# A change to a kernel

A Trainium2 kernel in raw Bass. Each change is traced through the code before it is run; then its result is given, and at the end why.

## The inputs

From the reference program:

~~~python
D_MODEL = 1024
BATCH = 1
SEQ = 512
DEPTH = 2
CHUNK = 64
D_MIX = D_MODEL
N_Q_HEADS = 8
N_KV_HEADS = 2
HEAD_DIM = 64
D_ATTN = N_Q_HEADS * HEAD_DIM
D_KV = N_KV_HEADS * HEAD_DIM
WINDOW = 128
WINDOW_CHUNKS = WINDOW // CHUNK
D_CONV = D_MIX // 4
CONV_WIDTH = 31
D_SC = D_MIX // 4
SC_WIDTH = 3
N_IN = D_ATTN + 2 * D_KV + 2 * D_CONV + 3 * D_SC
D_FF = 2816
RMS_EPS = 1e-6
LN_EPS = 1e-5
NEG_INF = -1e30
kernel_name = "hybrid_conformer_shortconv_swa_sink_encoder"
_drawn_inputs = setup_inputs
def setup_inputs(seed: int = 0) -> dict:
    key = jax.random.key(seed)
    ks = jax.random.split(key, 16)
    nrm = jax.random.normal
    f32 = jnp.float32
    x = nrm(ks[0], (BATCH, SEQ, D_MODEL), f32)
    g_norm = 1.0 + 0.02 * nrm(ks[1], (DEPTH, 3, D_MODEL), f32)
    w_ff_gate = nrm(ks[2], (DEPTH, 2, D_MODEL, D_FF), f32) * D_MODEL ** -0.5
    w_ff_up = nrm(ks[3], (DEPTH, 2, D_MODEL, D_FF), f32) * D_MODEL ** -0.5
    w_ff_down = nrm(ks[4], (DEPTH, 2, D_FF, D_MODEL), f32) * D_FF ** -0.5
    w_in = nrm(ks[5], (DEPTH, D_MODEL, N_IN), f32) * D_MODEL ** -0.5
    w_dw31 = nrm(ks[6], (DEPTH, CONV_WIDTH, D_CONV), f32) * CONV_WIDTH ** -0.5
    b_dw31 = 0.02 * nrm(ks[7], (DEPTH, D_CONV), f32)
    g_ln_conv = 1.0 + 0.02 * nrm(ks[8], (DEPTH, D_CONV), f32)
    b_ln_conv = 0.02 * nrm(ks[9], (DEPTH, D_CONV), f32)
    w_sc3 = nrm(ks[10], (DEPTH, SC_WIDTH, D_SC), f32) * SC_WIDTH ** -0.5
    sinks = 0.5 * nrm(ks[11], (DEPTH, N_Q_HEADS), f32)
    g_grp = 1.0 + 0.02 * nrm(ks[12], (DEPTH, D_MIX), f32)
    w_out = nrm(ks[13], (DEPTH, D_MIX, D_MODEL), f32) * D_MIX ** -0.5
    g_final = 1.0 + 0.02 * nrm(ks[14], (D_MODEL,), f32)
    return {"x": x, "g_norm": g_norm, "w_ff_gate": w_ff_gate, "w_ff_up": w_ff_up,
            "w_ff_down": w_ff_down, "w_in": w_in, "w_dw31": w_dw31, "b_dw31": b_dw31,
            "g_ln_conv": g_ln_conv, "b_ln_conv": b_ln_conv, "w_sc3": w_sc3, "sinks": sinks,
            "g_grp": g_grp, "w_out": w_out, "g_final": g_final}
def setup_inputs(seed=0):
    import zlib
    import numpy as np
    out = dict(_drawn_inputs(seed))
    spreads = {}
    factors = {'g_ln_conv': 4.74, 'b_ln_conv': 4.794, 'sinks': 8.0, 'g_grp': 2.827, 'g_final': 2.886}
    for name, (base, spread) in spreads.items():
        noise = np.random.default_rng([zlib.crc32(name.encode()), seed]).standard_normal(out[name].shape)
        drawn = base * np.exp(spread * noise) if base else spread * noise
        out[name] = __import__('jax').numpy.asarray(drawn.astype(out[name].dtype))
    for name, factor in factors.items():
        out[name] = (out[name] * factor).astype(out[name].dtype)
    return out
~~~

## The kernel

This version passes the check below. Parts that the changes do not touch are left out, as marked.

~~~python
from contextlib import ExitStack
import concourse.bass as bass
from concourse import mybir
F32 = mybir.dt.float32
F32R = mybir.dt.float32r
ALU = mybir.AluOpType
ACT = mybir.ActivationFunctionType
AX = mybir.AxisListType
P = 128
RMS_EPS = 1e-6
LN_EPS = 1e-5
CHUNK = 64
HEADS, KV_HEADS, HEAD_DIM = 8, 2, 64
RAW = 2
RING = 4
def encoder_trunk(nc, x_in, g_norm, w_gate, w_up, w_down, w_in, w_dw31, b_dw31, g_ln, b_ln, w_sc3,
                  sinks, g_grp, w_out, g_final, out):
    _, T, D = x_in.shape
    L, _, _, FF = w_gate.shape
    N_IN = w_in.shape[2]
    KD = D // P
    FT = FF // P
    HALF = FT // 2
    NT = T // P
    UT = N_IN // P
    TAPS = w_dw31.shape[1]
    SC_TAPS = w_sc3.shape[1]
    D_ATTN = HEADS * HEAD_DIM
    D_CONV = w_dw31.shape[2]
    CT = D_CONV // P
    assert (KD, NT, UT, CT) == (8, 4, 16, 2) and T == 512 and FT % 2 == 0 and D_ATTN == 4 * P
    CA, CG, UK, UV, UQ, SB, SC, SX = [0, 2], [1, 3], 4, 5, 6, 10, 12, 14
# ... lines 33 to 35 left out
    GATE_UP, DOWN, W_IN, W_OUT = 0, 2 * FT, 2 * FT + 2 * KD, 2 * FT + 2 * KD + UT
    FFN = [0, W_OUT + KD]
    UNITS = FFN[1] + 2 * FT + 2 * KD
    PROJ = [0, 2 * FT, 2 * FT + UT]
    PROJS = PROJ[2] + 2 * FT
    RES = [0, KD, 2 * KD]
    RESES = 3 * KD
    NORM_FFN0, NORM_MIX, NORM_ATTN, NORM_FFN1 = range(4)
    NORMS = 4
    NORM_LN, NORM_CONV, NORM_SC = range(3)
    NORMS_B = 3
    PAIRS = T // (2 * CHUNK)
    TAP_BLOCKS = [6, 6, 6, 4, 4, 4]
    assert sum(TAP_BLOCKS) == TAPS - 1
    C_NORM = 0
    C_GRP = C_NORM + 3 * L * KD + KD
    C_BDW = C_GRP + L * KD
    C_GLN = C_BDW + L * CT
    C_BLN = C_GLN + L * CT
# ... lines 55 to 58 left out
    with ExitStack() as ctx:
        def sb(name, shape, dt=F32):
            return ctx.enter_context(nc.sbuf_tensor(name, shape, dt))
        def sem(name):
            return ctx.enter_context(nc.semaphore(name))
# ... lines 64 to 68 left out
        wl = sb("wl", [P, RING, HALF, P], F32R)
        sq = sb("sq", [P, 2, T])
        acc = sb("acc", [P, T])
# ... lines 72 to 77 stand in the diff
        ones = sb("ones", [P, P])
        rstd_b = sb("rstd_b", [P, T])
        sink = sb("sink", [P, L * KV_HEADS * 4])
# ... lines 81 to 95 left out
        uq = u[:, UQ:UQ + 4, :].rearrange("p j t -> p (j t)").rearrange("p (n j q) -> p n j q", j=4, q=CHUNK)
# ... lines 97 to 112 left out
        ynat = at("ynat", [P, NT, D])
        bank = [ctx.enter_context(nc.psum_tensor(f"bank{i}", [P, T], F32)) for i in range(8)]
        RES_BANK, STAT, SCORES, PROBS_T, HEADS_OUT = 4, 6, 2, 4, 7
        raw_landed = [sem(f"raw_landed{i}") for i in range(RAW)]
        in_landed = [sem(f"in_landed{i}") for i in range(NT)]
# ... lines 118 to 124 left out
        xh_ready = sem("xh_ready")
        xl_ready = sem("xl_ready")
# ... lines 127 to 134 stand in the diff
        prod_ready = sem("prod_ready")
        acth_ready = sem("acth_ready")
# ... lines 137 to 139 left out
        par_t = sem("par_t")
        in_t = sem("in_t")
# ... lines 142 to 147 stand in the diff
        ln_ready = sem("ln_ready")
        silu_conv = sem("silu_conv")
# ... lines 150 to 158 stand in the diff
        v_t = sem("v_t")
        v_ready = sem("v_ready")
# ... lines 161 to 166 left out
        o_ready = sem("o_ready")
        o_read = sem("o_read")
        sqa_ready = sem("sqa_ready")
        sqa_sum = sem("sqa_sum")
        passed = sem("passed")
        y_t = sem("y_t")
# ... lines 173 to 178 stand in the diff
        up_v = w_up.rearrange("l j (k p) f -> l j p k f", p=P)
        down_v = w_down.rearrange("l j (h k p) c -> l j h p k c", p=P, h=2)
# ... lines 181 to 186 left out
        GROUP_TILES = [[4, 5], [6, 7], [0, 1, 2, 3]]
        @block.sync
        def _(sp):
# ... lines 190 to 280 left out
        def _(act):
# ... lines 282 to 301 left out
            def split(l, n, tiles):
                n, s, landed = n
                act.wait_ge(raw_landed[s % 2], landed)
                act.wait_ge(unit_done, l * UNITS + n + 1)
                nc.scalar.copy(wh[:, s % RING, 0:tiles, :], raw[:, s % RAW, 0:tiles, :]).then_inc(hi_ready, 1)
            def unit(l, n):
                return n, n, l * PER_SLOT[n % 2] + 16 * (n // 2 + 1) + extra(n)
            def loop_unit(l, n0, i, k):
                return n0 + 4 * i + k, k, l * PER_SLOT[k % 2] + 16 * (n0 // 2 + k // 2 + 1) + extra(n0 + k) + 32 * i
            def scaled_x(count, d, column):
                cnt, first = count
                act.wait_ge(x_ready, cnt + 1)
                nc.scalar.activation(xh[:, d, :], x[:, d, :], ACT.Copy, scale=column).then_inc(xh_ready, 1)
                squares(first, x[:, d, :])
            def squares(s, src, shaped=lambda ap: ap):
                n, parity, skip = s
                if not skip:
# ... lines 319 to 327 stand in the diff
                return uq[:, :, t - UQ, :] if UQ <= t < UQ + 4 else u[:, t, :]
            act.wait_ge(par_t, 2)
            nc.scalar.copy(par[:, :], bank[STAT][:, 0:N_PAR])
            nc.scalar.copy(dw[:, :], bank[STAT][:, P:P + N_DW]).then_inc(const_ready, 1)
# ... lines 332 to 334 left out
            def ffn(l, j, last_tiles, last_ahead):
                base = FFN[j]
                def hidden(f, a, b):
# ... lines 338 to 340 left out
                    for n, tiles in (a, b):
                        split(l, n, tiles)
                    act.wait_ge(prod_ready, F + 1)
# ... lines 344 to 350 stand in the diff
                    for h in range(2):
                        hidden(2 * i + h, *[(loop_unit(l, base + 4, i, 2 * h + k), KD) for k in range(2)])
# ... lines 353 to 371 left out
                for h in range(2):
                    s, xd = residual(KD - 2 + h, None)
                    squares((s, h, False), xd)
                    for n in last_ahead[h]:
                        split(l, unit(l, n), last_tiles)
            with nc.scalar.Fori(0, L) as l:
# ... lines 378 to 390 stand in the diff
                    if p:
                        act.wait_ge(probsT_ready, 2 * (l * PAIRS + p))
                    for kv in range(2):
                        for g in range(4):
                            keys = CHUNK if p == 0 and g < 2 else P
                            i = 4 * kv + g
                            nc.scalar.activation(probs[:, kv, g, 0:keys], bank[SCORES + kv][:, g * P:g * P + keys],
                                                 ACT.Exp, bias=soft[:, S_NEG, p, i:i + 1], scale=HEAD_DIM ** -0.5,
                                                 accum_out=soft[:, S_SUM, p, i:i + 1])
                    nc.scalar.activation(soft[:, S_ES, p, :], soft[:, S_SINK, p, :], ACT.Exp).then_inc(exp_ready, 1)
                def copy_probsT(p):
                    for kv in range(2):
                        act.wait_ge(probsT_ready, 2 * (l * PAIRS + p) + kv + 1)
                        if p:
                            act.wait_ge(o_ready, l * PAIRS + p)
                        nc.scalar.copy(probsT[:, kv, :, :].rearrange("p g q -> p (g q)"), bank[PROBS_T + kv][:, :])\
                            .then_inc(probsT_read, 1)
                def heads_squares(p):
                    act.wait_ge(o_read, l * PAIRS + p + 1)
                    if p:
                        act.wait_ge(sqa_sum, 3 * (l * PAIRS + p))
                    nc.scalar.activation(gate[:, :], uq[:, 2 * p:2 * p + 2, :, :].rearrange("p c j q -> p (c j q)"),
                                         ACT.Square).then_inc(sqa_ready, 1)
                def squares_b(norm, c, src):
                    if norm:
                        act.wait_ge(statb_ready, l * NORMS_B + norm)
# ... lines 417 to 425 stand in the diff
                        nc.scalar.copy(chunked(yh[:, y0 + i, :], t), tile(t)).then_inc(yh_ready, 1)
                for b in range(2):
                    act.wait_ge(v_t, 2 * l + b + 1)
# ... lines 429 to 447 stand in the diff
                    nc.scalar.activation(u[:, CA[c], :], u[:, CA[c], :], ACT.Silu,
                                         bias=par[:, bass.ds(l * CT + C_BLN + c, 1)],
                                         scale=par[:, bass.ds(l * CT + C_GLN + c, 1)]).then_inc(silu_conv, 1)
# ... lines 451 to 472 stand in the diff
                        for d in range(d0, d0 + n):
                            r = KD + l * RESES + RES[1] + d
                            act.wait_ge(x_ready, r + 1)
                            apart(act)
                            nc.scalar.activation(xh[:, d, :], x[:, d, :], ACT.Copy,
                                                 scale=par[:, bass.ds(l * 3 * KD + C_NORM + 2 * KD + d, 1)])\
                                .then_inc(xh_ready, 1)
                            if d < 2:
                                act.wait_ge(statb_ready, l * NORMS_B + NORMS_B)
                                nc.scalar.activation(sq[:, d % 2, :], x[:, d, :], ACT.Square).then_inc(sq_ready, 1)
                            else:
# ... lines 484 to 495 stand in the diff
            dve.sem_inc(lo_ready, RAW)
            dve.sem_inc(proj_read, 4)
            def split(l, n, s, tiles):
                dve.wait_ge(hi_ready, l * UNITS + n + 1)
                nc.vector.tensor_tensor(wl[:, s % RING, 0:tiles, :], raw[:, s % RAW, 0:tiles, :],
                                        wh[:, s % RING, 0:tiles, :].bitcast(F32), ALU.subtract)\
                    .then_inc(lo_ready, 1)
            def low_x(cnt, d, column):
                xd, hd, ld = (t[:, d, :] if isinstance(d, int) else t[:, bass.ds(d, 1), :].rearrange("p a t -> p (a t)")
                              for t in (x, xh, xl))
# ... lines 506 to 522 stand in the diff
            for d in range(KD):
                low_x(d, d, par[:, C_NORM + d:C_NORM + d + 1])
            dve.wait_ge(par_landed, 16 * PAR_LOADS)
            for h in range(2):
                src = sinknat[64 * h:64 * h + 64, :].rearrange("p (c r s) -> p c r s", r=2, s=2)[:, :, :, h]
                to = sink[64 * h:64 * h + 64, :].rearrange("p (c n r) -> p c n r", n=2, r=2)
                for n in range(2):
                    nc.vector.tensor_copy(to[:, :, n, :], src).then_inc(sinks_ready, 1)
            def ffn(l, j, last_tiles, last_ahead):
                base = FFN[j]
                def hidden(f, ahead):
# ... lines 534 to 542 left out
                    nc.vector.tensor_tensor(prod[:, :], bank[b + 1][:, :], rstd[:, :], ALU.mult).then_inc(proj_read, 2)
# ... lines 544 to 547 left out
                    nc.vector.tensor_tensor(prod[:, :], gate[:, :], prod[:, :], ALU.mult).then_inc(prod_ready, 1)
                    dve.wait_ge(acth_ready, F + 1)
# ... lines 550 to 556 stand in the diff
                    for h in range(2):
                        hidden(2 * i + h, ([(4 * i + base + 4 + 2 * h + k, 2 * h + k, KD) for k in range(2)], h))
                for h in range(2):
                    hidden(FT - 2 + h, ([(base + DOWN + 2 * h + k, 2 * h + k, HALF) for k in range(2)], h))
                def residual(d, h):
                    r = l * RESES + RES[2 * j] + d
                    dve.wait_ge(unit_done, l * UNITS + base + DOWN + 2 * d + RING + 2)
                    xd = x[:, bass.ds(d, 1), :].rearrange("p a t -> p (a t)")
                    nc.vector.scalar_tensor_tensor(out=xd, in0=bank[RES_BANK + h][:, :], scalar=0.5, in1=xd,
                                                   op0=ALU.mult, op1=ALU.add).then_inc(x_ready, 1)
                    low_x(KD + r, d, par[:, bass.ds(l * 3 * KD + C_NORM + (2 * j + 1) * KD + d, 1)])
                with nc.vector.Fori(0, KD // 2 - 1) as i:
                    for h in range(2):
                        residual(2 * i + h, h)
                        for k in range(2):
                            split(l, 4 * i + base + DOWN + 4 + 2 * h + k, 2 * h + k, HALF)
                for h in range(2):
# ... lines 574 to 585 stand in the diff
                    inst.then_inc(vec_step, 1)
                def steps_done(back=0):
                    dve.wait_ge(vec_step, l * VEC_STEPS + own[0] - back)
                def take(i):
                    dve.wait_ge(unit_done, l * UNITS + W_IN + i + 1 + RING)
                    b = i % 4 if i < SB else i % 2
                    if UQ <= i < UQ + 4:
                        nc.vector.tensor_tensor(uq[:, :, i - UQ, :], chunked(bank[b][:, :], i), chunked(rstd[:, :], i),
                                                ALU.mult).then_inc(proj_read, 1)
                    else:
                        nc.vector.tensor_tensor(u[:, i, :], bank[b][:, :], rstd[:, :], ALU.mult).then_inc(proj_read, 1)
                def taken(i):
                    dve.wait_ge(proj_read, l * PROJS + PROJ[1] + i + 1 + 4)
                def chunked(ap, t):
                    return ap.rearrange("p (n q) -> p n q", q=CHUNK) if UQ <= t < UQ + 4 else ap
# ... lines 601 to 614 stand in the diff
                        sc = bank[SCORES + kv][:, :].rearrange("p (g k) -> p g k", k=P)
# ... lines 616 to 629 left out
                def normalise(p):
                    dve.wait_ge(exp_ready, l * PAIRS + p + 1)
                    step(nc.vector.tensor_tensor(soft[:, S_DEN, p, :], soft[:, S_SUM, p, :], soft[:, S_ES, p, :],
                                                 ALU.add))
                    steps_done()
                    step(nc.vector.reciprocal(soft[:, S_R, p, :], soft[:, S_DEN, p, :]))
                    steps_done()
                    for i in range(8):
# ... lines 638 to 655 stand in the diff
                                                       scalar=par[:, bass.ds(l * KD + C_GRP + y0 + i, 1)],
                                                       in1=chunked(r[:, :], t), op0=ALU.mult, op1=ALU.mult)\
                            .then_inc(y_ready, 1)
                def low_y(tiles, y0, ready0):
                    for i, t in enumerate(tiles):
                        dve.wait_ge(yh_ready, l * KD + ready0 + i + 1)
                        nc.vector.tensor_tensor(chunked(yl[:, y0 + i, :], t), tile(t),
                                                chunked(yh[:, y0 + i, :].bitcast(F32), t), ALU.subtract)\
                            .then_inc(yl_ready, 1)
                def short_conv(c):
                    step(nc.vector.tensor_tensor(cx[:, c, SC_TAPS - 1:SC_TAPS - 1 + T], u[:, SC + c, :],
                                                 u[:, SX + c, :], ALU.mult))
                    for t in range(SC_TAPS):
                        steps_done()
                        w = par[:, bass.ds(l * SC_TAPS * CT + C_SC3 + CT * t + c, 1)]
                        if t == 0:
                            step(nc.vector.tensor_scalar(u[:, SC + c, :], cx[:, c, 0:T], w, None, ALU.mult))
                        else:
                            step(nc.vector.scalar_tensor_tensor(out=u[:, SC + c, :], in0=cx[:, c, t:t + T], scalar=w,
                                                                in1=u[:, SC + c, :], op0=ALU.mult, op1=ALU.add))
                    steps_done()
                    nc.vector.tensor_tensor(u[:, SB + c, :], u[:, SB + c, :], u[:, SC + c, :], ALU.mult)\
                        .then_inc(sc_ready, 1)
                for m in range(CT):
                    for k in range(2):
                        take(2 * m + k)
                    for k in range(2):
                        split(l, W_IN + 4 + 2 * m + k, 2 * m + k, KD)
                    dve.wait_ge(sig_ready, l * CT + m + 1)
# ... lines 685 to 750 stand in the diff
                for i, (g, d0, n) in enumerate(WO):
                    if g == ATTN_G:
                        dve.wait_ge(unit_done, l * UNITS + W_OUT + i + 1 + RING)
                        for d in range(d0, d0 + n):
                            nc.vector.tensor_tensor(x[:, d, :], bank[d][:, :], x[:, d, :], ALU.add).then_inc(x_ready, 1)
                        for d in range(d0, d0 + n):
                            low_x(KD + l * RESES + RES[1] + d, d,
                                  par[:, bass.ds(l * 3 * KD + C_NORM + 2 * KD + d, 1)])
                    split(l, W_OUT + 4 + i, i % 4, KD)
                ffn(l, 1, None, [(), ()])
# ... lines 761 to 771 stand in the diff
            pe.sem_inc(unit_done, RING)
            pe.wait_ge(const_ready, 2)
            pe.wait_ge(par_landed, 16 * PAR_LOADS)
            nc.tensor.transpose(bank[STAT][:, 0:N_PAR], parnat[0:N_PAR, :], ident[0:N_PAR, 0:N_PAR]).then_inc(par_t, 1)
            nc.tensor.transpose(bank[STAT][:, P:P + N_DW], dwnat[0:N_DW, :], ident[0:N_DW, 0:N_DW]).then_inc(par_t, 1)
            for d in range(KD):
                if d >= 2:
                    pe.wait_ge(x_ready, d - 1)
                for t in range(NT):
                    if d == 0:
                        pe.wait_ge(in_landed[t], 16)
                    mm = nc.tensor.transpose(bank[RES_BANK + d % 2][:, t * P:(t + 1) * P],
                                             xnat[:, t, d * P:(d + 1) * P], ident[:, :])
                mm.then_inc(in_t, 1)
# ... lines 786 to 789 left out
            def projection(l, n, s, b, reads, done):
                pe.wait_ge(lo_ready, l * UNITS + n + 1 + RAW)
                pe.wait_ge(proj_read, reads)
                for k in range(KD):
# ... lines 794 to 811 stand in the diff
                        pair(l, 4 * i + base + 2 * h, 4 * i + q0 + 2 * h, h, done)
                with nc.tensor.Fori(0, KD // 2) as i:
                    for h in range(2):
# ... lines 815 to 817 left out
                        for k in range(2):
                            s = 2 * h + k
                            pe.wait_ge(lo_ready, l * UNITS + 2 * d + base + DOWN + k + 1 + RAW)
                            for t in range(HALF):
                                f = k * HALF + t
                                pe.wait_ge(actl_ready, (2 * l + j) * FT + f + 1)
                                mm = tile_product(bank[RES_BANK + h][:, :], s, t, acth[:, f, :], actl[:, f, :],
                                                  f == 0, f == FT - 1)
                            mm.then_inc(unit_done, 1)
            with nc.tensor.Fori(0, L) as l:
                ffn(l, 0)
                done = l * RESES + KD
                def take_in(i):
# ... lines 831 to 840 stand in the diff
                    for kv in range(2):
                        rows = slice(64 * kv, 64 * kv + 64)
                        for c in range(2):
# ... lines 844 to 846 left out
                            for pr in range(2):
                                g = (2 * c + pr) * P
                                mm = nc.tensor.matmul(
# ... lines 850 to 864 left out
                def heads(p):
                    if p:
                        pe.wait_ge(o_read, l * PAIRS + p)
                    for kv in range(2):
                        pe.wait_ge(probsT_read, 2 * (l * PAIRS + p) + kv + 1)
                        apart(pe)
                        for c in range(2):
                            n = 2 * p + c
                            K = CHUNK if n == 0 else P
                            mm = nc.tensor.matmul(bank[HEADS_OUT][64 * kv:64 * kv + 64, c * 256:(c + 1) * 256],
                                                  vtok[0:K, n, 64 * kv:64 * kv + 64],
                                                  probsT[0:K, kv, 2 * c:2 * c + 2, :], start=True, stop=True)
                    mm.then_inc(o_ready, 1)
                def project_y(i):
                    g, d0, n = WO[i]
                    tiles = GROUP_TILES[g]
                    pe.wait_ge(lo_ready, l * UNITS + W_OUT + i + 1 + RAW)
                    for dd in range(n):
                        for k, y in enumerate(tiles):
                            pe.wait_ge(yl_ready, l * KD + (0, 2, 4)[g] + k + 1)
                            mm = tile_product(bank[d0 + dd][:, :], i % RING, k * n + dd, yh[:, y, :], yl[:, y, :],
# ... lines 886 to 894 stand in the diff
                    for i in range(4):
                        t0 = max(0, (4 * b + i - 1) * CHUNK)
                        mm = nc.tensor.transpose(bank[PROBS_T + b][:, i * P:(i + 1) * P], u[:, UV, t0:t0 + P],
# ... lines 898 to 935 stand in the diff
            def tokens(t):
                for h in range(2):
                    if t >= 2:
                        pe.wait_ge(y_read[h], t - 1)
                    for k in range(4):
                        pe.wait_ge(y_scaled, 4 * h + k + 1)
                        mm = nc.tensor.transpose(bank[2 * (t % 2) + h][:, k * P:(k + 1) * P],
                                                 yT[:, 4 * h + k, t * P:(t + 1) * P], ident[:, :])
# ... lines 944 to 957 stand in the diff
def kernel(**inputs):
# ... lines 959 to 973 left out
~~~

## The check

Each version is built for the chip and then run in the instruction-level simulator with its race detector on. The run must end, and the outputs must be finite and agree with the reference within bounds. A version can fail by a data race, a semaphore race, a deadlock, NaN or inf, wrong values, a read of memory that it has not written, or a refusal by the build. The simulator fills memory that was never written with NaN and refuses most reads of bytes that still belong to an earlier tile.

## Change 1, to the kernel above

~~~diff
--- before.py
+++ after.py
@@ -72,6 +72,7 @@
         rstd = sb("rstd", [P, T])
         gate = sb("gate", [P, T])
         prod = sb("prod", [P, T])
+        small = sb("small", [P, 2, 2, NT])
         par = sb("par", [P, N_PAR])
         dw = sb("dw", [P, N_DW])
         ident = sb("ident", [P, P])
@@ -127,8 +128,10 @@
         sq_ready = sem("sq_ready")
         acc_ready = sem("acc_ready")
         stat_ready = sem("stat_ready")
-        var_ready = sem("var_ready")
         root_ready = sem("root_ready")
+        inv_ready = sem("inv_ready")
+        diag_ready = sem("diag_ready")
+        spread_ready = sem("spread_ready")
         rstd_ready = sem("rstd_ready")
         gate_ready = sem("gate_ready")
         silu_ready = sem("silu_ready")
@@ -142,6 +145,8 @@
         sinks_ready = sem("sinks_ready")
         sig_ready = sem("sig_ready")
         pads_zero = sem("pads_zero")
+        gated = sem("gated")
+        first_tap = sem("first_tap")
         conv_step = sem("conv_step")
         vec_step = sem("vec_step")
         mean_ready = sem("mean_ready")
@@ -150,9 +155,13 @@
         sc_ready = sem("sc_ready")
         sqb_ready = sem("sqb_ready")
         statb_ready = sem("statb_ready")
-        varb_ready = sem("varb_ready")
         rootb_ready = sem("rootb_ready")
+        invb_ready = sem("invb_ready")
+        diagb_ready = sem("diagb_ready")
+        spreadb_ready = sem("spreadb_ready")
         rstdb_ready = sem("rstdb_ready")
+        NORM_A = (stat_ready, root_ready, inv_ready, diag_ready, spread_ready, rstd_ready, rstd, 0)
+        NORM_B = (statb_ready, rootb_ready, invb_ready, diagb_ready, spreadb_ready, rstdb_ready, rstd_b, 1)
         y_ready = sem("y_ready")
         yh_ready = sem("yh_ready")
         yl_ready = sem("yl_ready")
@@ -173,6 +182,7 @@
         y_scaled = sem("y_scaled")
         y_read = [sem("y_read_scalar"), sem("y_read_vector")]
         block = ctx.enter_context(nc.Block())
+        eps_of = {RMS_EPS: RMS_EPS, LN_EPS: LN_EPS}
         def apart(eng):
             eng.sem_inc(passed, 1)
         gate_v = w_gate.rearrange("l j (k p) f -> l j p k f", p=P)
@@ -319,9 +329,15 @@
                     act.wait_ge(acc_ready, n - 1)
                     apart(act)
                 nc.scalar.activation(shaped(sq[:, parity, :]), src, ACT.Square).then_inc(sq_ready, 1)
-            def root(n, width=T):
-                act.wait_ge(var_ready, n + 1)
-                nc.scalar.activation(rstd[:, 0:width], rstd[:, 0:width], ACT.Sqrt).then_inc(root_ready, 1)
+            def root(stream, n, features, eps=RMS_EPS):
+                stat_s, root_s, *_, k = stream
+                act.wait_ge(stat_s, n + 1)
+                nc.scalar.activation(small[:, k, 0, :], bank[STAT][:, 0:NT], ACT.Sqrt, bias=eps_of[eps],
+                                     scale=1.0 / features).then_inc(root_s, 1)
+            def rsqrt_copy(stream, n):
+                *_, spread_s, rstd_s, to, _ = stream
+                act.wait_ge(spread_s, n + 1)
+                nc.scalar.copy(to[:, :], bank[STAT][:, :]).then_inc(rstd_s, 1)
             def chunked(ap, t):
                 return ap.rearrange("p (n q) -> p n q", q=CHUNK) if UQ <= t < UQ + 4 else ap
             def tile(t):
@@ -344,7 +360,8 @@
                     apart(act)
                     at_f = acth[:, f, :] if isinstance(f, int) else acth[:, bass.ds(f, 1), :].rearrange("p a t -> p (a t)")
                     nc.scalar.copy(at_f, prod[:, :]).then_inc(acth_ready, 1)
-                root(l * NORMS + (NORM_FFN0, NORM_FFN1)[j])
+                root(NORM_A, l * NORMS + (NORM_FFN0, NORM_FFN1)[j], D)
+                rsqrt_copy(NORM_A, l * NORMS + (NORM_FFN0, NORM_FFN1)[j])
                 for f in range(2):
                     hidden(f, *[(unit(l, base + 4 + 2 * f + k), KD) for k in range(2)])
                 with nc.scalar.Fori(1, FT // 2 - 1) as i:
@@ -378,13 +395,20 @@
                 for n in range(4):
                     split(l, unit(l, n), KD)
                 ffn(l, 0, KD, [(W_IN, W_IN + 1), (W_IN + 2, W_IN + 3)])
-                root(l * NORMS + NORM_MIX)
+                root(NORM_A, l * NORMS + NORM_MIX, D)
+                rsqrt_copy(NORM_A, l * NORMS + NORM_MIX)
                 for m in range(CT):
                     for k in range(2):
                         split(l, unit(l, W_IN + 4 + 2 * m + k), KD)
                     act.wait_ge(proj_read, l * PROJS + PROJ[1] + 2 * m + 2 + 4)
                     nc.scalar.activation(u[:, CG[m], :], u[:, CG[m], :], ACT.Sigmoid).then_inc(sig_ready, 1)
-                for i in range(4, 10):
+                for c in range(CT):
+                    act.wait_ge(gated, l * CT + c + 1)
+                    apart(act)
+                    nc.scalar.activation(u[:, CA[c], :], z[:, c, 0:T], ACT.Identity,
+                                         scale=dw[:, bass.ds(l * TAPS * CT + c, 1)],
+                                         bias=par[:, bass.ds(l * CT + C_BDW + c, 1)]).then_inc(first_tap, 1)
+                for i in range(4, 11):
                     split(l, unit(l, W_IN + 4 + i), KD)
                 def exps(p):
                     act.wait_ge(max_ready, l * PAIRS + p + 1)
@@ -417,9 +441,15 @@
                     elif c == 0:
                         act.wait_ge(acc_ready, KD + l * RESES + RES[1])
                     nc.scalar.activation(sq[:, c, :], src, ACT.Square).then_inc(sqb_ready, 1)
-                def root_b(norm):
-                    act.wait_ge(varb_ready, l * NORMS_B + norm + 1)
-                    nc.scalar.activation(rstd_b[:, :], rstd_b[:, :], ACT.Sqrt).then_inc(rootb_ready, 1)
+                def root_b(norm, eps=RMS_EPS):
+                    root(NORM_B, l * NORMS_B + norm, D_CONV, eps)
+                def copy_b(norm):
+                    rsqrt_copy(NORM_B, l * NORMS_B + norm)
+                def read_heads(p):
+                    act.wait_ge(o_ready, l * PAIRS + p + 1)
+                    nc.scalar.copy(uq[:, 2 * p:2 * p + 2, :, :].rearrange("p c j q -> p (c j q)"),
+                                   bank[HEADS_OUT][:, :]).then_inc(o_read, 1)
+                    heads_squares(p)
                 def high_y(tiles, y0, ready0):
                     for i, t in enumerate(tiles):
                         act.wait_ge(y_ready, l * KD + ready0 + i + 1)
@@ -429,19 +459,21 @@
                     nc.scalar.copy(vtok[:, 4 * b:4 * b + 4, :].rearrange("p n d -> p (n d)"), bank[PROBS_T + b][:, :])\
                         .then_inc(v_ready, 1)
                 exps(0)
-                split(l, unit(l, W_IN + 14), KD)
                 split(l, unit(l, W_IN + 15), KD)
                 copy_probsT(0)
                 exps(1)
                 split(l, unit(l, W_OUT + 0), KD)
-                heads_squares(0)
+                read_heads(0)
+                split(l, unit(l, W_OUT + 1), KD)
+                copy_probsT(1)
+                exps(2)
                 for c in range(CT):
                     act.wait_ge(ln_ready, l * 2 * CT + c + 1)
                     squares_b(NORM_LN, c, u[:, CA[c], :])
-                split(l, unit(l, W_OUT + 1), KD)
-                copy_probsT(1)
-                exps(2)
-                root_b(NORM_LN)
+                root_b(NORM_LN, LN_EPS)
+                split(l, unit(l, W_OUT + 2), KD)
+                read_heads(1)
+                copy_b(NORM_LN)
                 for c in range(CT):
                     act.wait_ge(ln_ready, l * 2 * CT + CT + c + 1)
                     apart(act)
@@ -451,22 +483,23 @@
                 for c in range(CT):
                     act.wait_ge(silu_conv, l * CT + c + 1)
                     squares_b(NORM_CONV, c, u[:, CA[c], :])
-                split(l, unit(l, W_OUT + 2), KD)
-                heads_squares(1)
+                split(l, unit(l, W_OUT + 3), KD)
                 root_b(NORM_CONV)
-                high_y(CA, 4, 0)
-                split(l, unit(l, W_OUT + 3), KD)
                 copy_probsT(2)
                 exps(3)
+                copy_b(NORM_CONV)
+                high_y(CA, 4, 0)
                 for c in range(CT):
                     act.wait_ge(sc_ready, l * CT + c + 1)
                     squares_b(NORM_SC, c, u[:, SB + c, :])
-                heads_squares(2)
+                read_heads(2)
                 root_b(NORM_SC)
+                copy_b(NORM_SC)
                 high_y([SB, SB + 1], 6, 2)
                 copy_probsT(3)
-                heads_squares(3)
-                root(l * NORMS + NORM_ATTN)
+                read_heads(3)
+                root(NORM_A, l * NORMS + NORM_ATTN, D_ATTN)
+                rsqrt_copy(NORM_A, l * NORMS + NORM_ATTN)
                 high_y([UQ + i for i in range(4)], 0, 4)
                 for i, (g, d0, n) in enumerate(WO):
                     if g == ATTN_G:
@@ -484,12 +517,12 @@
                                 squares((r, d % 2, False), x[:, d, :])
                     split(l, unit(l, W_OUT + 4 + i), KD)
                 ffn(l, 1, None, [(), ()])
-            root(L * NORMS, NT)
+            root(NORM_A, L * NORMS, D)
             for t in range(NT):
                 act.wait_ge(y_t, 2 * t + 1)
                 if t == 0:
-                    act.wait_ge(rstd_ready, L * NORMS + 1)
-                nc.scalar.activation(ynat[:, t, 0:T], bank[2 * (t % 2)][:, :], ACT.Copy, scale=rstd[:, t:t + 1])\
+                    act.wait_ge(inv_ready, L * NORMS + 1)
+                nc.scalar.activation(ynat[:, t, 0:T], bank[2 * (t % 2)][:, :], ACT.Copy, scale=small[:, 0, 1, t:t + 1])\
                     .then_inc(y_read[0], 1)
         @block.vector
         def _(dve):
@@ -506,17 +539,20 @@
                 dve.wait_ge(xh_ready, cnt + 1)
                 nc.vector.scalar_tensor_tensor(out=ld, in0=xd, scalar=column, in1=hd.bitcast(F32),
                                                op0=ALU.mult, op1=ALU.subtract).then_inc(xl_ready, 1)
-            def variance(n, features, eps, width=T):
-                dve.wait_ge(stat_ready, n + 1)
-                nc.vector.tensor_scalar(rstd[:, 0:width], bank[STAT][:, 0:width], 1.0 / features, eps, ALU.mult,
-                                        ALU.add).then_inc(var_ready, 1)
-            def inverse(n, width=T):
-                dve.wait_ge(root_ready, n + 1)
-                nc.vector.reciprocal(rstd[:, 0:width], rstd[:, 0:width]).then_inc(rstd_ready, 1)
-                dve.wait_ge(rstd_ready, n + 1)
-            def rsqrt(n, features, eps):
-                variance(n, features, eps)
-                inverse(n)
+            def inverse(stream, n):
+                _, root_s, inv_s, *_, k = stream
+                dve.wait_ge(root_s, n + 1)
+                nc.vector.reciprocal(small[:, k, 1, :], small[:, k, 0, :]).then_inc(inv_s, 1)
+            def rsqrt_diagonal(stream, n):
+                _, _, inv_s, diag_s, _, _, to, k = stream
+                inverse(stream, n)
+                dve.wait_ge(inv_s, n + 1)
+                for t in range(NT):
+                    d = nc.vector.tensor_scalar(to[:, t * P:(t + 1) * P], ident[:, :], small[:, k, 1, t:t + 1], None,
+                                                ALU.mult)
+                d.then_inc(diag_s, 1)
+            def rsqrt_there(stream, n):
+                dve.wait_ge(stream[5], n + 1)
             for d in range(KD):
                 dve.wait_ge(in_t, d + 1)
                 nc.vector.tensor_copy(x[:, d, :], bank[RES_BANK + d % 2][:, :]).then_inc(x_ready, 1)
@@ -550,7 +586,8 @@
                     hi, lo = (t[:, f, :] if isinstance(f, int) else t[:, bass.ds(f, 1), :].rearrange("p a t -> p (a t)")
                               for t in (acth, actl))
                     nc.vector.tensor_tensor(lo, prod[:, :], hi.bitcast(F32), ALU.subtract).then_inc(actl_ready, 1)
-                rsqrt(l * NORMS + (NORM_FFN0, NORM_FFN1)[j], D, RMS_EPS)
+                rsqrt_diagonal(NORM_A, l * NORMS + (NORM_FFN0, NORM_FFN1)[j])
+                rsqrt_there(NORM_A, l * NORMS + (NORM_FFN0, NORM_FFN1)[j])
                 for f in range(2):
                     hidden(f, ([(base + 4 + 2 * f + k, 2 * f + k, KD) for k in range(2)], f))
                 with nc.vector.Fori(1, FT // 2 - 1) as i:
@@ -574,12 +611,13 @@
                     residual(KD - 2 + h, h)
                     for n in last_ahead[h]:
                         split(l, n, n, last_tiles)
-            CONV_STEPS = CT + CT * TAPS
+            CONV_STEPS = CT * (TAPS - 1)
             with nc.vector.Fori(0, L) as l:
                 for n in range(4):
                     split(l, n, n, KD)
                 ffn(l, 0, KD, [(W_IN, W_IN + 1), (W_IN + 2, W_IN + 3)])
-                rsqrt(l * NORMS + NORM_MIX, D, RMS_EPS)
+                rsqrt_diagonal(NORM_A, l * NORMS + NORM_MIX)
+                rsqrt_there(NORM_A, l * NORMS + NORM_MIX)
                 own = [0]
                 def step(inst):
                     own[0] += 1
@@ -601,14 +639,22 @@
                 def tile(t):
                     return uq[:, :, t - UQ, :] if UQ <= t < UQ + 4 else u[:, t, :]
                 def taps(block):
-                    before = 1 + sum(TAP_BLOCKS[:block])
-                    with nc.vector.Fori(0, TAP_BLOCKS[block]) as t:
+                    first = 1 + sum(TAP_BLOCKS[:block])
+                    count = TAP_BLOCKS[block]
+                    def tap(c, t):
+                        nc.vector.scalar_tensor_tensor(
+                            out=u[:, CA[c], :], in0=z[:, c, bass.ds(t, T)],
+                            scalar=dw[:, bass.ds(l * TAPS * CT + CT * t + c, 1)],
+                            in1=u[:, CA[c], :], op0=ALU.mult, op1=ALU.add).then_inc(conv_step, 1)
+                    if block == 0:
                         for c in range(CT):
-                            dve.wait_ge(conv_step, l * CONV_STEPS + CT * t + CT * before + c + 1)
-                            nc.vector.scalar_tensor_tensor(
-                                out=u[:, CA[c], :], in0=z[:, c, bass.ds(t + before, T)],
-                                scalar=dw[:, bass.ds(l * TAPS * CT + CT * t + CT * before + c, 1)],
-                                in1=u[:, CA[c], :], op0=ALU.mult, op1=ALU.add).then_inc(conv_step, 1)
+                            dve.wait_ge(first_tap, l * CT + c + 1)
+                            tap(c, first)
+                        first, count = first + 1, count - 1
+                    with nc.vector.Fori(0, count) as t:
+                        for c in range(CT):
+                            dve.wait_ge(conv_step, l * CONV_STEPS + CT * t + CT * (first - 2) + c + 1)
+                            tap(c, t + first)
                 def maxima(p):
                     dve.wait_ge(scores_ready, l * PAIRS + p + 1)
                     for kv in range(2):
@@ -638,18 +684,10 @@
                         t = nc.vector.tensor_scalar(probs[:, i // 4, i % 4, :], probs[:, i // 4, i % 4, :],
                                                     soft[:, S_R, p, i:i + 1], None, ALU.mult)
                     t.then_inc(probs_ready, 1)
-                def read_heads(p):
-                    dve.wait_ge(o_ready, l * PAIRS + p + 1)
-                    nc.vector.tensor_copy(uq[:, 2 * p:2 * p + 2, :, :].rearrange("p c j q -> p (c j q)"),
-                                          bank[HEADS_OUT][:, :]).then_inc(o_read, 1)
-                def variance_b(norm, eps):
-                    dve.wait_ge(statb_ready, l * NORMS_B + norm + 1)
-                    nc.vector.tensor_scalar(rstd_b[:, :], bank[STAT][:, :], 1.0 / D_CONV, eps, ALU.mult, ALU.add)\
-                        .then_inc(varb_ready, 1)
-                def inverse_b(norm):
-                    dve.wait_ge(rootb_ready, l * NORMS_B + norm + 1)
-                    nc.vector.reciprocal(rstd_b[:, :], rstd_b[:, :]).then_inc(rstdb_ready, 1)
-                    dve.wait_ge(rstdb_ready, l * NORMS_B + norm + 1)
+                def diagonal_b(norm):
+                    rsqrt_diagonal(NORM_B, l * NORMS_B + norm)
+                def there_b(norm):
+                    rsqrt_there(NORM_B, l * NORMS_B + norm)
                 def scale_y(tiles, y0, r):
                     for i, t in enumerate(tiles):
                         nc.vector.scalar_tensor_tensor(out=tile(t), in0=tile(t),
@@ -685,66 +723,57 @@
                     if m == 0:
                         dve.wait_ge(pads_zero, l + 1)
                     nc.vector.tensor_tensor(z[:, m, TAPS - 1:TAPS - 1 + T], u[:, CA[m], :], u[:, CG[m], :], ALU.mult)\
-                        .then_inc(conv_step, 1)
-                for c in range(CT):
-                    dve.wait_ge(conv_step, l * CONV_STEPS + c + 1)
-                    nc.vector.tensor_scalar(u[:, CA[c], :], z[:, c, 0:T], dw[:, bass.ds(l * TAPS * CT + c, 1)],
-                                            par[:, bass.ds(l * CT + C_BDW + c, 1)], ALU.mult, ALU.add)\
-                        .then_inc(conv_step, 1)
+                        .then_inc(gated, 1)
                 for i in range(4, 10):
                     take(i)
-                    split(l, W_IN + 4 + i, i % 4, KD)
                     if i % 2:
                         taps(i // 2 - 2)
+                    split(l, W_IN + 4 + i, i % 4, KD)
+                take(10)
                 maxima(0)
-                take(10)
                 split(l, W_IN + 14, 2, KD)
                 taps(3)
                 normalise(0)
                 take(11)
+                taps(4)
                 split(l, W_IN + 15, 3, KD)
-                taps(4)
                 maxima(1)
                 take(12)
+                taps(5)
                 split(l, W_OUT + 0, 0, KD)
-                taps(5)
                 normalise(1)
-                read_heads(0)
                 dve.wait_ge(mean_ready, l + 1)
                 for c in range(CT):
                     nc.vector.scalar_tensor_tensor(out=u[:, CA[c], :], in0=bank[STAT][:, :], scalar=-1.0 / D_CONV,
                                                    in1=u[:, CA[c], :], op0=ALU.mult, op1=ALU.add).then_inc(ln_ready, 1)
                 take(13)
+                maxima(2)
                 split(l, W_OUT + 1, 1, KD)
-                maxima(2)
-                variance_b(NORM_LN, LN_EPS)
-                inverse_b(NORM_LN)
-                dve.wait_ge(ln_ready, l * 2 * CT + CT)
+                diagonal_b(NORM_LN)
+                take(14)
+                taken(14)
+                short_conv(0)
+                there_b(NORM_LN)
                 for c in range(CT):
                     nc.vector.tensor_tensor(u[:, CA[c], :], u[:, CA[c], :], rstd_b[:, :], ALU.mult).then_inc(ln_ready, 1)
-                take(14)
+                normalise(2)
                 split(l, W_OUT + 2, 2, KD)
-                read_heads(1)
-                normalise(2)
-                taken(14)
-                short_conv(0)
-                variance_b(NORM_CONV, RMS_EPS)
-                inverse_b(NORM_CONV)
-                scale_y(CA, 4, rstd_b)
-                low_y(CA, 4, 0)
+                diagonal_b(NORM_CONV)
                 take(15)
-                split(l, W_OUT + 3, 3, KD)
                 maxima(3)
                 taken(15)
                 short_conv(1)
-                read_heads(2)
+                there_b(NORM_CONV)
+                scale_y(CA, 4, rstd_b)
+                low_y(CA, 4, 0)
+                split(l, W_OUT + 3, 3, KD)
                 normalise(3)
-                variance_b(NORM_SC, RMS_EPS)
-                inverse_b(NORM_SC)
+                diagonal_b(NORM_SC)
+                there_b(NORM_SC)
                 scale_y([SB, SB + 1], 6, rstd_b)
                 low_y([SB, SB + 1], 6, 2)
-                read_heads(3)
-                rsqrt(l * NORMS + NORM_ATTN, D_ATTN, RMS_EPS)
+                rsqrt_diagonal(NORM_A, l * NORMS + NORM_ATTN)
+                rsqrt_there(NORM_A, l * NORMS + NORM_ATTN)
                 scale_y([UQ + i for i in range(4)], 0, rstd)
                 low_y([UQ + i for i in range(4)], 0, 4)
                 assert own[0] == VEC_STEPS
@@ -761,11 +790,11 @@
             for d in range(KD):
                 c = C_NORM + 3 * L * KD + d
                 nc.vector.tensor_scalar(yT[:, d, :], x[:, d, :], par[:, c:c + 1], None, ALU.mult).then_inc(y_scaled, 1)
-            variance(L * NORMS, D, RMS_EPS, NT)
-            inverse(L * NORMS, NT)
+            inverse(NORM_A, L * NORMS)
+            dve.wait_ge(inv_ready, L * NORMS + 1)
             for t in range(NT):
                 dve.wait_ge(y_t, 2 * t + 2)
-                nc.vector.tensor_scalar(ynat[:, t, T:2 * T], bank[2 * (t % 2) + 1][:, :], rstd[:, t:t + 1], None,
+                nc.vector.tensor_scalar(ynat[:, t, T:2 * T], bank[2 * (t % 2) + 1][:, :], small[:, 0, 1, t:t + 1], None,
                                         ALU.mult).then_inc(y_read[1], 1)
         @block.tensor
         def _(pe):
@@ -794,18 +823,32 @@
                     pe.wait_ge(xl_ready, done + k + 1)
                     mm = tile_product(bank[b][:, :], s, k, xh[:, k, :], xl[:, k, :], k == 0, k == KD - 1)
                 mm.then_inc(unit_done, 1)
-            def stat(n, squares_done):
+            def sum_features(stat_s, tiles):
+                for t in range(NT):
+                    for i, tile in enumerate(tiles):
+                        mm = nc.tensor.matmul(bank[STAT][:, t:t + 1], tile[:, t * P:(t + 1) * P], ones[:, 0:1],
+                                              start=i == 0, stop=i == len(tiles) - 1)
+                mm.then_inc(stat_s, 1)
+            def stat(squares_done):
                 pe.wait_ge(acc_ready, squares_done)
-                nc.tensor.matmul(bank[STAT][:, :], ones[:, :], acc[:, :], start=True, stop=True)\
-                    .then_inc(stat_ready, 1)
+                sum_features(stat_ready, [acc])
+            def spread(stream, n):
+                _, _, _, diag_s, spread_s, _, src, _ = stream
+                pe.wait_ge(diag_s, n + 1)
+                nc.tensor.matmul(bank[STAT][:, :], ones[:, :], src[:, :], start=True, stop=True).then_inc(spread_s, 1)
+            def project_pair(l, n, q, h, done, between):
+                for k in range(2):
+                    projection(l, n + k, 2 * h + k, 2 * h + k, l * PROJS + q + k + 1, done)
+                    if k == 0:
+                        between()
             def pair(l, n, q, h, done):
                 for k in range(2):
                     projection(l, n + k, 2 * h + k, 2 * h + k, l * PROJS + q + k + 1, done)
             def ffn(l, j):
                 base, q0 = FFN[j], PROJ[2 * j]
                 done = l * RESES + (0, 2 * KD)[j]
-                pair(l, base, q0, 0, done)
-                stat(l * NORMS + (NORM_FFN0, NORM_FFN1)[j], done + KD)
+                project_pair(l, base, q0, 0, done, lambda: stat(done + KD))
+                spread(NORM_A, l * NORMS + (NORM_FFN0, NORM_FFN1)[j])
                 pair(l, base + 2, q0 + 2, 1, done)
                 with nc.tensor.Fori(1, FT // 2) as i:
                     for h in range(2):
@@ -831,10 +874,10 @@
                     projection(l, W_IN + i, i % 4, i % 4 if i < SB else i % 2,
                                l * PROJS + PROJ[1] + i + 1 + (0 if i < SB else 2), done)
                 def stat_b(norm):
-                    for c in range(CT):
-                        pe.wait_ge(sqb_ready, l * NORMS_B * CT + norm * CT + c + 1)
-                        mm = nc.tensor.matmul(bank[STAT][:, :], ones[:, :], sq[:, c, :], start=c == 0, stop=c == CT - 1)
-                    mm.then_inc(statb_ready, 1)
+                    pe.wait_ge(sqb_ready, (l * NORMS_B + norm + 1) * CT)
+                    sum_features(statb_ready, [sq[:, c, :] for c in range(CT)])
+                def spread_b(norm):
+                    spread(NORM_B, l * NORMS_B + norm)
                 def scores(p):
                     if p:
                         pe.wait_ge(exp_ready, l * PAIRS + p)
@@ -886,9 +929,10 @@
                                               g == CONV_G and k == 0, g == ATTN_G and k == 3)
                     mm.then_inc(unit_done, 1)
                 take_in(0)
+                stat(done + KD)
                 take_in(1)
-                stat(l * NORMS + NORM_MIX, done + KD)
-                for i in range(2, 10):
+                spread(NORM_A, l * NORMS + NORM_MIX)
+                for i in range(2, 11):
                     take_in(i)
                 pe.wait_ge(proj_read, l * PROJS + PROJ[1] + 10 + 4)
                 for b in range(2):
@@ -898,38 +942,42 @@
                                                  ident[:, :])
                     mm.then_inc(v_t, 1)
                 scores(0)
-                take_in(10)
                 take_in(11)
+                take_in(12)
                 transpose_probs(0)
                 scores(1)
-                take_in(12)
                 heads(0)
-                pe.wait_ge(conv_step, l * CONV_STEPS_ALL + CONV_STEPS_ALL)
+                take_in(13)
+                pe.wait_ge(conv_step, (l + 1) * CONV_STEPS_ALL)
+                pe.wait_ge(rstd_ready, l * NORMS + NORM_MIX + 1)
                 for c in range(CT):
                     mm = nc.tensor.matmul(bank[STAT][:, :], ones[:, :], u[:, CA[c], :], start=c == 0, stop=c == CT - 1)
                 mm.then_inc(mean_ready, 1)
-                take_in(13)
                 transpose_probs(1)
                 scores(2)
+                heads(1)
                 pe.wait_ge(ln_ready, l * 2 * CT + CT)
                 stat_b(NORM_LN)
                 take_in(14)
-                heads(1)
+                spread_b(NORM_LN)
+                take_in(15)
                 stat_b(NORM_CONV)
-                take_in(15)
                 transpose_probs(2)
                 scores(3)
+                spread_b(NORM_CONV)
                 heads(2)
-                stat_b(NORM_SC)
                 pe.wait_ge(proj_read, l * PROJS + PROJ[2] + 4)
                 pe.wait_ge(exp_ready, (l + 1) * PAIRS)
                 project_y(0)
+                pe.wait_ge(rstdb_ready, l * NORMS_B + NORM_CONV + 1)
+                stat_b(NORM_SC)
                 transpose_probs(3)
+                spread_b(NORM_SC)
                 heads(3)
                 project_y(1)
                 pe.wait_ge(sqa_sum, (l + 1) * 3 * PAIRS)
-                nc.tensor.matmul(bank[STAT][:, :], ones[:, :], prod[:, :], start=True, stop=True)\
-                    .then_inc(stat_ready, 1)
+                sum_features(stat_ready, [prod])
+                spread(NORM_A, l * NORMS + NORM_ATTN)
                 for i in range(2, KD):
                     project_y(i)
                 ffn(l, 1)
@@ -944,14 +992,11 @@
                     mm.then_inc(y_t, 1)
             tokens(0)
             pe.wait_ge(acc_ready, L * RESES + KD)
-            for t in range(NT):
-                mm = nc.tensor.matmul(bank[STAT][:, t:t + 1], acc[:, t * P:(t + 1) * P], ones[:, 0:1],
-                                      start=True, stop=True)
-            mm.then_inc(stat_ready, 1)
+            sum_features(stat_ready, [acc])
             for t in range(1, NT):
                 tokens(t)
 PAR_LOADS = 14
-CONV_STEPS_ALL = 2 + 2 * 31
+CONV_STEPS_ALL = 2 * 30
 VEC_STEPS = 4 * 4 + 2 * 4
 _INS = ["x", "g_norm", "w_ff_gate", "w_ff_up", "w_ff_down", "w_in", "w_dw31", "b_dw31",
         "g_ln_conv", "b_ln_conv", "w_sc3", "sinks", "g_grp", "w_out", "g_final"]
~~~

### Trace

1. The hunks in order.
- `small` [P,2,2,NT] is added, 64 bytes per partition.
- `var_ready` and `varb_ready` go. Inv, diag and spread semaphores come for two streams, `NORM_A` (rstd, slot 0) and `NORM_B` (rstd_b, slot 1), with `gated` and `first_tap`.
- `eps_of` maps each epsilon to itself, a Python float.
- ACT: `root` reads bank 6 columns 0:4 with scale and bias; `rsqrt_copy` copies bank 6 to rstd or rstd_b. ACT also takes tap 0 and `read_heads`, and its queue is reordered.
- DVE: reciprocal on `small`, four diagonal blocks, tap 0 gone, reordered queue.
- PE: `sum_features` and `spread` on bank 6, reordered queue.
- Constants: `CONV_STEPS_ALL` 60; the final norm uses `small`.

2. Does the new arithmetic give the same value? `sum_features` uses tile columns as stationary operand and `ones[:, 0:1]` as moving operand, so bank 6 [token, t] holds the sum for token t*128+p. Root gives sqrt(sum/features + eps), the reciprocal inverts it, and `ident * small[:, k, 1, t:t+1]` puts it on a diagonal. `ones.T @ diagonal` then gives every partition the value of its column's token, the layout `rstd` had. For `sq` the two matmuls of one column run before the next column starts; per the Trainium skill's PSUM page, `first_mm` clears bits and not data, so finished columns survive. The arithmetic is right.

3. Who writes `small` before it is read? `small[:, k, 0]` is written by ACT with `root_s`, and DVE waits `root_s` before `reciprocal`. `small[:, k, 1]` is guarded by `dve.wait_ge(inv_s, n + 1)`. At the end ACT waits `inv_ready, L * NORMS + 1`; there are 4 increments per layer plus one, so 4L+1 is reached. `ident` is first read by DVE after root, hence after PE's `const_ready, 2`. These close.

4. Can bank 6 be overwritten while ACT copies it? For one layer:
- FFN0's copy precedes `rstd_ready`, then DVE's `proj_read`, and PE's later projections wait on that before the MIX stat.
- The mean has `pe.wait_ge(rstd_ready, l * NORMS + NORM_MIX + 1)`, 4l+2, the MIX copy.
- LN stat waits `ln_ready` 4l+2, after DVE's mean reads.
- CONV stat waits its `sqb_ready`, posted by ACT after `copy_b(NORM_LN)`.
- SC stat waits `rstdb_ready` 3l+2, the CONV copy.
- ATTN sums wait `sqa_sum` 12(l+1), needing `heads_squares(3)`, which ACT issues after `copy_b(NORM_SC)`.
- The next FFN stat needs squares issued after the ATTN copy.
Each write is behind the preceding read. The `WO` table is left out, so the later bank 6 projection order is not printed.

5. Are rstd and rstd_b safe? DVE writes the diagonal, PE reads it after `diag_s`, ACT overwrites after `spread_s`, and DVE reads after `rsqrt_there`. Printed readers of the old value are on DVE, and DVE's wait on `root_s` ahead of the next diagonal covers them, through the waits of ACT and PE. No unordered pair appears.

6. Tap counts. `gated` and `first_tap` rise by 2 per layer. Block 0 issues tap 1 for c=0 and 1, reaching conv_step 2, then first=2, count=5. Trip t=0, c=0 waits 1; t=4, c=1 waits 10, and 11 have been posted. Block 1 has first=7 and waits 11 for c=0, exactly tap 6 of c=0. The last trip, tap 30 at c=1, waits 2*3 + 2*25 + 2 = 58, which is tap 29 of c=1. The total is 60, as PE's `(l + 1) * CONV_STEPS_ALL` expects. ACT's tap 0 reads `z` after `gated`, which follows `pads_zero`; its `u[:, CA[c], :]` overwrite follows the gating read. This closes.

7. Does the reordered mix block deadlock? W14's ACT split needs W10 done; PE runs `take_in(10)` before the V transposes and needs takes 0 to 8 plus the W10 split, both from DVE's loop. DVE's `maxima(0)` needs scores after ten takes, then its W14 split finds hi from ACT. W15 needs W11, which PE issues after `scores(0)`. WO0 needs W12, also issued before `transpose_probs(0)`. `exps(1)` needs `scores(1)`, after `normalise(0)`.

8. The middle: `mean_ready` needs heads(0), `take_in(13)` and 60 taps. ACT posts heads(0)'s probsT in `copy_probsT(0)`, and DVE finishes `taps(5)` before waiting for the mean. WO2 needs W14: PE does `take_in(14)` before `spread_b(NORM_LN)`. WO3 needs W15, before CONV stat. `spread_b(NORM_LN)` waits a diagonal that DVE writes before `take(14)`.

9. The end: `transpose_probs(2)` needs `normalise(2)`, after LN scaling; `scores(3)` feeds `maxima(3)`, before `there_b(NORM_CONV)`. PE's spread follows scores(3), so ACT's exps(3), then `copy_b(NORM_CONV)`, proceeds. `project_y(0)` needs conv yl, posted by `low_y(CA, 4, 0)`. `spread_b(NORM_SC)` follows `transpose_probs(3)`, which needs `normalise(3)`, ahead of DVE's `diagonal_b(NORM_SC)`. Heads(3) needs `copy_probsT(3)`, after SC high_y. No cycle is found.

10. `read_heads` on ACT writes `uq` chunks 2p and 2p+1 after `o_ready`; PE's score reads of those chunks precede. `heads_squares` waits its own `o_read`. DVE's ATTN scaling reads uq after `rstd_ready`, posted by ACT after read_heads(3). This closes.

11. Operands of each new ACT call. Tap 0 uses `scale=dw[:, ...]` and `bias=par[:, ...]`, [P,1] pointers. `rsqrt_copy` is a plain copy. `root` passes `bias=eps_of[eps]`, that is 1e-6 or 1e-5 as a Python float, with `ACT.Sqrt`. Does a [P,1] constant stand behind it? Every other printed bias, `soft[:, S_NEG, ...]` and `par[:, ...]`, is an SBUF column; the old `root` gave no bias, because DVE added eps. No printed hunk allocates or fills an epsilon column, and `eps_of`, a lookup, returns only its key. The Trainium skill's ScalarE page says the instruction itself can carry immediate scale and bias, so the chip does not rule it out. Whether the builder turns an arbitrary float bias for a non-copy function into an operand is not shown; if it wants a prepared constant column, none exists for 1e-6 or 1e-5 and the build stops at the first `root`. This stays open.

12. Weighing: ordering, counts, banks and values close on the printed lines. The one operand with no printed backing is the float bias of `root`, met while the kernel is being built and hence ahead of any run-time fault. It is a possible fault, since the hardware permits an immediate. The forecast leans to a refusal by the build, with a pass as the alternative; the riskiest run-time access, stat_b(SC) over bank 6, closes on the `rstdb_ready` wait.

Verdict before the run: the build refuses it (chance of passing: 36 in 100).

### Result

The version passed the check.

## Why change 1 passed

A near version deadlocked:

~~~text
DeadlockException: Deadlock detected!
simulate(): machine quiescent with 6 timeline(s) still parked — deadlock:
  Core 0: DVE waits for an instruction of its own.
  The program has branches, so an instruction said to be still to come may never run.
  Core 0: DVE is stuck at I-6399 (FusedRegOps, just before kernel.py:648): conv_step (Sem137) is 0 and must be >= 1. DVE I-2535 (TensorScalarPtr, kernel.py:648) would add 1, but comes 2 instructions after this wait, on the same engine; 11 more instructions would add to it.
[cut]
~~~

From that version to this one:

~~~diff
--- before.py
+++ after.py
@@ -640,14 +640,20 @@
                     return uq[:, :, t - UQ, :] if UQ <= t < UQ + 4 else u[:, t, :]
                 def taps(block):
-                    before = 1 + sum(TAP_BLOCKS[:block])
-                    with nc.vector.Fori(0, TAP_BLOCKS[block]) as t:
+                    first = 1 + sum(TAP_BLOCKS[:block])
+                    count = TAP_BLOCKS[block]
+                    def tap(c, t):
+                        nc.vector.scalar_tensor_tensor(
+                            out=u[:, CA[c], :], in0=z[:, c, bass.ds(t, T)],
+                            scalar=dw[:, bass.ds(l * TAPS * CT + CT * t + c, 1)],
+                            in1=u[:, CA[c], :], op0=ALU.mult, op1=ALU.add).then_inc(conv_step, 1)
+                    if block == 0:
                         for c in range(CT):
-                            if block == 0:
-                                dve.wait_ge(first_tap, l * CT + c + 1)
-                            dve.wait_ge(conv_step, l * CONV_STEPS + CT * t + CT * (before - 2) + c + 1 + CT)
-                            nc.vector.scalar_tensor_tensor(
-                                out=u[:, CA[c], :], in0=z[:, c, bass.ds(t + before, T)],
-                                scalar=dw[:, bass.ds(l * TAPS * CT + CT * t + CT * before + c, 1)],
-                                in1=u[:, CA[c], :], op0=ALU.mult, op1=ALU.add).then_inc(conv_step, 1)
+                            dve.wait_ge(first_tap, l * CT + c + 1)
+                            tap(c, first)
+                        first, count = first + 1, count - 1
+                    with nc.vector.Fori(0, count) as t:
+                        for c in range(CT):
+                            dve.wait_ge(conv_step, l * CONV_STEPS + CT * t + CT * (first - 2) + c + 1)
+                            tap(c, t + first)
                 def maxima(p):
                     dve.wait_ge(scores_ready, l * PAIRS + p + 1)
~~~

The easiest place to break was the first trip of `taps`. The change moves tap 0 to ACT, which posts `first_tap`, and the gating now posts `gated`. So `conv_step` is 0 when `taps(0)` begins in layer 0, and only DVE's own taps raise it.

The `if block == 0:` arm keeps this right. Tap 1 of each `c` waits only for `first_tap, l * CT + c + 1`, ordering it after ACT's write of `u[:, CA[c], :]`, and posts `conv_step` twice. The loop then starts at `first` 2, waiting for 1 with 2 posted. The last wait is 58, tap 29 of c=1, and the layer's total is 60.

The near version also waited for `CT * (before - 2) + c + 1 + CT`. At l=0, t=0, c=0, before=1 that is -2+1+2 = 1. The message says exactly this: `conv_step` "is 0 and must be >= 1", and I-2535 would add 1 but comes after the wait on the same engine. The rule comes from the message and the code: a wait cannot be met by an increment behind it on its own engine. In the first kernel the gating and tap 0 posted `conv_step` ahead of the loop.

On a chip. No chip run of this version is shown, and a pass in the simulator leaves that open.

The trace in hindsight. Step 11 went wrong and step 12 built the forecast on it. It read `bias=eps_of[eps]` and asked for a prepared constant column, because the other printed biases are SBUF columns. That pattern is not a rule. The same step cited the ScalarE page, which gives ACTIVATE "immediates or `[128,1]` per-partition pointer operands" for scale and bias and even times the immediate form. The step assumed the builder might need a column that nothing filled, though no printed line or page gives such a requirement; the build accepted the float. The page and the float in `eps_of` were enough to weigh this as a small doubt, not the leading forecast.

The counts in step 6 hold on recount (1, 10 with 11 posted, 11, 58, 60). It closed the real risk, without remarking that tap 1 must not wait on `conv_step`. Step 4 omits `spread` overwriting bank 6 after root's read; the chain `root_s`, `inv_s`, `diag_s` orders that.

To carry over. When the first step of a counted chain moves to another engine, recount the first wait with real numbers and check that its increments come before it, not from the instruction it guards. Where the ScalarE page allows an immediate bias, a float there is weak ground for a refusal.
